# A change to a kernel

A Trainium2 kernel in raw Bass. Each change is traced through the code before it is run; then its result is given, and at the end why.

## The inputs

From the reference program:

~~~python
D_MODEL = 1024
BATCH = 1
SEQ = 256
DEPTH = 2
GRID_W = 64
CTX_LEN = 256
HEAD_DIM = 64
NORM_EPS = 1e-6
POOL_WIDTH = D_MODEL // 4
POOL_WINDOWS = (2, 4, 8, 16)
POOL_GROUP = POOL_WIDTH // 4
GLA_WIDTH = D_MODEL // 4
GLA_DK = 64
GLA_DV = 64
GLA_HEADS = GLA_WIDTH // GLA_DV
GLA_GATE_RANK = 16
GLA_GATE_NORM = 16.0
GLA_CHUNK = 64
ATTN_WIDTH = D_MODEL // 2
ATTN_Q_HEADS = ATTN_WIDTH // HEAD_DIM
ATTN_KV_HEADS = ATTN_Q_HEADS // 4
ATTN_KV_WIDTH = ATTN_KV_HEADS * HEAD_DIM
Q_BLOCK = 128
ROPE_THETA = 10000.0
MLP_HIDDEN = 4 * D_MODEL
IN_SIZES = (POOL_WIDTH,
            GLA_HEADS * GLA_DK, GLA_HEADS * GLA_DK,
            GLA_WIDTH, GLA_WIDTH,
            GLA_GATE_RANK, GLA_GATE_RANK,
            ATTN_WIDTH, ATTN_KV_WIDTH, ATTN_KV_WIDTH)
IN_WIDTH = sum(IN_SIZES)
MIX_WIDTH = POOL_WIDTH + GLA_WIDTH + ATTN_WIDTH
N_MIXERS = 2
RMS_EPS = 1e-6
L2_EPS = 1e-6
GDN_HEADS = 8
GDN_DK = 128
GDN_DV = 128
GDN_CONV = 4
GDN_CHUNK = 64
N_DIL_GROUPS = 3
def setup_inputs(seed=0):
    out = dict(first_inputs(seed))
    for name, value in second_inputs(seed + 1).items():
        if name != "x":
            out[name + "_2"] = value
    return out
def setup_inputs(seed=0):
    import zlib
    import numpy as np
    out = dict(_drawn_inputs(seed))
    spreads = {}
    factors = {'g_mix': 2.881,
     'b_gate': 7.24,
     'g_gla': 7.588,
     'g_q': 8.0,
     'g_k': 8.0,
     'norm_mix_2': 4.828,
     'norm_ffn_2': 5.134,
     'gdn_norm_w_2': 8.0,
     'dil_q_norm_2': 23.267,
     'dil_k_norm_2': 21.939}
    for name, (base, spread) in spreads.items():
        noise = np.random.default_rng([zlib.crc32(name.encode()), seed]).standard_normal(out[name].shape)
        drawn = base * np.exp(spread * noise) if base else spread * noise
        out[name] = __import__('jax').numpy.asarray(drawn.astype(out[name].dtype))
    for name, factor in factors.items():
        out[name] = (out[name] * factor).astype(out[name].dtype)
    return out
~~~

## The kernel

This version passes the check below. Parts that the changes do not touch are left out, as marked.

~~~python
from contextlib import ExitStack
import numpy as np
import concourse.bass as bass
from concourse import mybir
F32 = mybir.dt.float32
F32R = mybir.dt.float32r
U8 = mybir.dt.uint8
ALU = mybir.AluOpType
ACT = mybir.ActivationFunctionType
AX = mybir.AxisListType
D = 1024
UW = 2080
HID = 4096
FFH = 2816
EPS = 1e-6
NRAW = 3
# ... lines 17 to 31 left out
    def then_inc(self, signal, *keys):
        by = signal.up(keys)
        if self.ins is not None:
            self.ins.then_inc(signal.sem, by)
# ... lines 36 to 40 left out
    def wait_ge(self, signal, key):
        if self.eng is None:
            return
        v = signal.at[key]
        if self.held.get(signal, 0) < v:
            self.held[signal] = v
            self.eng.wait_ge(signal.sem, v)
    def matmul(self, o, l, r, start, stop):
        return Made(None if self.eng is None else self.eng.matmul(o, l, r, start=start, stop=stop))
# ... lines 50 to 55 left out
    def act(self, o, i, f, **k):
        return Made(None if self.eng is None else self.eng.activation(o, i, f, **k))
    def copy(self, o, i):
        return Made(None if self.eng is None else self.eng.tensor_copy(o, i))
    def tt(self, o, a, b, op):
        return Made(None if self.eng is None else self.eng.tensor_tensor(o, a, b, op))
    def ts(self, o, a, s1, s2, op0, op1=None):
        if self.eng is None:
            return Made(None)
        if s2 is None:
            return Made(self.eng.tensor_scalar(o, a, s1, None, op0))
        return Made(self.eng.tensor_scalar(o, a, s1, s2, op0, op1))
    def stt(self, o, a, s, b, op0, op1):
        return Made(None if self.eng is None else self.eng.scalar_tensor_tensor(o, a, s, b, op0, op1))
# ... lines 70 to 77 left out
    def dma(self, o, i):
        return Made(None if self.eng is None else self.eng.dma_start(o, i))
# ... lines 80 to 89 left out
        self.aps, self.bank, self.before, self.had = aps, {}, {}, {}
# ... lines 91 to 93 left out
        self.had[b] = key
# ... lines 95 to 102 left out
def weave(*streams):
    live = [[0.0, 1.0 / n, g] for g, n in streams]
    while live:
        x = min(live, key=lambda y: y[0])
        x[0] += x[1]
        if next(x[2], live) is live:
            live = [y for y in live if y is not x]
def run(*streams):
    for g in streams:
        for _ in g:
            pass
# ... lines 114 to 117 left out
def h4(ap):
    return ap.rearrange("p (h n) -> p h n", h=4)
def program(nc, T, out):
    ctx = ExitStack()
    with ctx:
# ... lines 123 to 129 left out
        AR = sb("AR", 15360)
        ARr = alias("ARR", 15360, F32R, ar0)
# ... lines 132 to 145 left out
        XR = sb("XR", 4096)
        XN = sb("XN", 2048)
# ... lines 148 to 152 left out
        KZ = sb("KZ", 1024)
        banks = Banks([ctx.enter_context(nc.psum_tensor(f"ps{i}", [128, 512], F32))[:, :] for i in range(8)])
        gring, ring, oring, aring, lring, pring = [Ring(0) for _ in range(6)]
        XRt = XR[:, :].rearrange("p (t d) -> p t d", t=4)
        XNb = [XN[:, 0:1024], XN[:, 1024:2048]]
# ... lines 158 to 163 left out
        def small(n):
            a = at[0]
            at[0] += n
            assert at[0] <= 1744
            return SM[:, a:a + n]
        NH = small(32)
# ... lines 170 to 178 left out
        ALD = small(16)
        WP = small(256).rearrange("p (l a d) -> p l a d", l=2, a=2)
        ecol = small(8)
        s_pj = [small(8) for _ in range(4)]
# ... lines 183 to 188 stand in the diff
        s_go = [small(4) for _ in range(4)]
        s_dau = small(24)
# ... lines 191 to 201 left out
        ld_c, ld_id, ld_x, ld_ctx, ld_small, ld_wg, ld_cf, ld_mu, ld_gf, ld_row, ld_di, ld_lm, ld_xr, st_out = [
# ... lines 203 to 209 left out
        act_tn, pool_tn, dve_tn, pe_tn = [signal(n) for n in ("norm_act", "norm_rstd", "norm_dve", "norm_turn")]
# ... lines 211 to 214 left out
        pe_ga, act_ga, dve_ga, dve_rs, pool_rs = [signal(n) for n in ("gate_pe", "gate_act", "gate_dve", "res_dve", "res_pool")]
        act_hd, pool_hd, dve_hd = [signal(n) for n in ("hid_act", "hid_pool", "hid_dve")]
# ... lines 217 to 219 left out
        pe, act, dve, pool, sp = [Engine() for _ in range(5)]
        def wait_free(key):
            had = banks.before.get(key)
            if had is None or pe.eng is None:
                return
            for s in signals:
                if ("free", had) in s.at:
                    pe.wait_ge(s, ("free", had))
                    return
# ... lines 229 to 236 stand in the diff
                if split:
                    split_tiles.append(t)
# ... lines 239 to 250 left out
        def load_weights():
            for t in tiles:
                if t.i >= NRAW:
                    had = tiles[t.i - NRAW]
# ... lines 255 to 275 left out
        def act_splits(now):
            while due(act.j, now):
                t = split_tiles[act.j]
                had = held(t)
                for h, a, b in halves_of(t):
                    act.wait_ge(w_land[t.i % NRAW], t.i)
                    if had is not None:
                        act.wait_ge(pe_gemm, ("used", had.i))
                    act.act(t.hi[:, a:b], t.raw[:, a:b], ACT.Copy).then_inc(act_w, ("hi", t.i, h))
                act.j += 1
        def dve_splits(now):
            while due(dve.j, now):
                t = split_tiles[dve.j]
                for h, a, b in halves_of(t):
                    dve.wait_ge(act_w, ("hi", t.i, h))
                    dve.tt(t.lo[:, a:b], t.raw[:, a:b], t.hi[:, a:b].bitcast(F32), ALU.subtract).then_inc(dve_w, ("lo", t.i, h))
                dve.j += 1
        def spec(name, idx, k0, nk, c0, n):
# ... lines 294 to 301 stand in the diff
                hi, lo = t.of(t.hi), t.of(t.lo)
                if c == 0:
                    banks.take((key, ti), r)
                    wait_free((key, ti))
                o = banks.of((key, ti))[:, 0:n]
                for k in range(t.nk):
                    kk = t.k0 - ws[0][2] + k
                    pe.wait_ge(dve_w, ("lo", t.i, 2 * k // t.nk))
                    need(kk, ti)
                    lh, ll = lhs(kk, ti)
                    m = pe.matmul3(o, lh, ll, hi[:, k, :], lo[:, k, :], kk == 0, kk == nk - 1)
                said = [("used", t.i)] if ti == tls[-1] else []
                if c == len(ws) - 1:
                    said.append(("acc", key, ti))
# ... lines 316 to 331 stand in the diff
                yield
        def pool_rows(key, ws, tls, evac=None):
            for c, w in enumerate(ws):
                for ti in tls:
# ... lines 336 to 413 left out
        def block(t, ti):
            wide = t in ("in0", "mlp0", "in1", "mlp1")
            c = ti if wide else ti - 2
            n = 512 if wide else 256
            return THv(n), TLv(n), slice(128 * c, 128 * c + 128)
        def act_square(t, ti, c, junk=None):
            said = ("sq", t, ti, c)
            if junk is None:
                o = XNb[ti % 2][:, 512 * c:512 * c + 512]
            else:
                if act.squared:
# ... lines 425 to 437 stand in the diff
            dve.wait_ge(pool_tn, ("rstd", t, ti))
            if had is not None:
                dve.wait_ge(pe_tn, ("turn", t, had, 1))
                if row is None:
                    dve.wait_ge(dve_tn, ("lo", t, had, 1))
            xb, s = XNb[ti % 2], s_tn[ti][:, 0:1]
            if row is None:
                dve.ts(xb, XRt[:, ti, :], s, None, ALU.mult).then_inc(dve_tn, ("xn", t, ti))
            else:
                dve.stt(xb, XRt[:, ti, :], s, row, ALU.mult, ALU.mult).then_inc(dve_tn, ("xn", t, ti))
        def pe_norm(t, ti, r=ring):
            xb = XNb[ti % 2]
            for h in range(2):
                key = ("tn", t, ti, h)
                b = banks.take(key, r)
                wait_free(key)
                pe.wait_ge(dve_tn, ("xn", t, ti))
                for i in range(4):
                    k = 4 * h + i
                    m = pe.transpose(b[:, 128 * i:128 * i + 128], xb[:, 128 * k:128 * k + 128], IDN)
                m.then_inc(pe_tn, ("turn", t, ti, h))
        def act_turned(t, ti, modulated):
            hi, _, cs = block(t, ti)
            xb = XNb[ti % 2]
            for h in range(2):
                ks = slice(4 * h, 4 * h + 4)
# ... lines 464 to 469 left out
                if h == 0:
# ... lines 471 to 474 left out
                    m.then_inc(act_tn, ("free", ("tn", t, ti, 0)), ("gain", t, ti))
                    act.wait_ge(act_tn, ("gain", t, ti))
                else:
                    act.wait_ge(dve_tn, ("gain", t, ti))
                act.act(hi[:, ks, cs], h4(xb[:, 512 * h:512 * h + 512]), ACT.Copy).then_inc(act_tn, ("hi", t, ti, h))
        def dve_turned(t, ti, modulated):
            hi, lo, cs = block(t, ti)
            xb = XNb[ti % 2]
            if modulated:
                g, sh, done = gain_of(t, ti)
                b = banks.of(("tn", t, ti, 1))
                dve.wait_ge(pe_tn, ("turn", t, ti, 1))
                dve.wait_ge(dve_mod, done)
                for i in range(4):
# ... lines 489 to 503 stand in the diff
                hi, lo, cs = block(t, ti)
                return hi[:, k, cs], lo[:, k, cs]
            return lhs
# ... lines 507 to 597 left out
        def pool_start():
            pool.memset(NH, -0.5).then_inc(pool_c, "nh")
            pool.wait_ge(dve_c, "wz")
            for l in range(2):
                for d in range(2):
                    pool.dma(WG[16 * d:16 * d + 16, l, 256 * d:256 * d + 256], T["w_gate"][l, d]).then_inc(ld_wg, "all")
# ... lines 604 to 609 stand in the diff
        GQT, GKT = [x[:, 0:2, :] for x in GLAQK], [x[:, 2:4, :] for x in GLAQK]
# ... lines 611 to 629 left out
        TLSQ = ((0, 1), (2, 3))
# ... lines 631 to 636 left out
        PSTEPS = [[(n, c, ti) for sq in sqs for n in names_of(l, sq) for c in range(2) for ti in TLSQ[sq]] for l, sqs in PASSES]
# ... lines 638 to 1386 left out
        def pool_gla(l, sq):
# ... lines 1388 to 1425 left out
            pool.tt(s, s, NH[:, 0:8], ALU.pow).then_inc(did, ("rstd", l))
# ... lines 1427 to 1432 left out
        def gla_waits(engine, l, sq):
            if sq == 0:
                engine.wait_ge(dve_tn, ("xn", f"in{l}", 3 if l == 0 else 1))
                engine.wait_ge(act_tn, ("sq", f"in{l}", 3 if l == 0 else 1, 1))
        def per(l):
            return 8 if l == 0 else 16
        def parts(l):
            return 32 // per(l)
# ... lines 1441 to 1453 stand in the diff
                 (0, 1): (6400, 8448, [AR[:, 10496 + 512 * i:11008 + 512 * i] for i in range(5)], AR[:, 13056:14080]),
                 (1, 1): (0, 4096, [AR[:, 8192 + 512 * i:8704 + 512 * i] for i in range(10)], AR[:, 13312:14336])}
        def hidden(l, sq):
            return [ARr[:, o:o + 256 * per(l)].rearrange("p (f t) -> p f t", t=256) for o in PLACE[l, sq][0:2]]
        TMPS = {}
        for l_, sq_ in PLACE:
            TMPS[l_, sq_] = [("r", l_, "o", c, ti) for c in range(2) for ti in TLSQ[sq_]]
            for hc in range(parts(l_)):
                TMPS[l_, sq_] += [("u", l_, sq_, hc, c) for c in range(per(l_) // 2)]
                TMPS[l_, sq_] += [("r", l_, hc, c, ti) for c in range(2) for ti in TLSQ[sq_]]
# ... lines 1464 to 1474 stand in the diff
            wait_free(key)
# ... lines 1476 to 1490 left out
        def gate_wait(engine, l, sq, jj):
            if jj == 0:
                engine.wait_ge(pe_gl[sq], ("turn", l))
                engine.wait_ge(dve_mx, ("at", l, 2 * sq + 1))
            else:
                engine.wait_ge(dve_rs, ("mul", ("r", l, "o", 1, 2 * sq + 1)))
        GATES = {("rows", "o", 0, 0, 1): (0, 0), ("rows", "o", 0, 1, 0): (0, 1), ("up", 0, 1, 0): (1, 0), ("up", 0, 1, 1): (1, 1)}
        def dve_residual(l, sq, stage, c, ti):
            key, gkey = ("r", l, stage, c, ti), ("rows", l, sq, stage, c)
            jj = 0 if stage == "o" else 1
            wait_tmp(dve, l, sq, key)
            dve.wait_ge(*((act_ga, ("gate", l, jj, sq, 0)) if c == 0 else (dve_ga, ("gate", l, jj, sq, 1))))
# ... lines 1503 to 1510 stand in the diff
                pool.wait_ge(ld_xr, ("rows", sq))
# ... lines 1512 to 1518 stand in the diff
        def pe_close(t, sq, j, r):
            if j >= 2:
                pe_norm(t, TLSQ[sq][j - 2], r)
        def act_close(t, sq, j):
            ti = TLSQ[sq][j % 2]
            if j < 2:
                act.wait_ge(*sum_of(t, ti, 1))
                act_square(t, ti, 1)
            else:
                act_turned(t, ti, True)
        def act_first(t, sq, i):
            ti = TLSQ[sq][i]
            act.wait_ge(*sum_of(t, ti, 0))
            if (t, sq) == ("mlp0", 1):
                act.wait_ge(pe_tn, ("turn", "in1", i, 1))
# ... lines 1534 to 1546 stand in the diff
                yield
        def act_next(sq):
            for i in range(2):
                act_first("in1", sq, i)
# ... lines 1551 to 1561 left out
        def pe_cols_half(key, t, f, nt, cs, need):
            hi, lo = t.of(t.hi), t.of(t.lo)
# ... lines 1564 to 1569 left out
            for k in range(8):
                pe.wait_ge(dve_w, ("lo", t.i, k // 4))
# ... lines 1572 to 1578 left out
        def dve_halves(signal, o, key, f, *said):
            b = banks.of((key, f))
            dve.wait_ge(pe_gemm, ("acc", key, f))
            dve.reduce(o, b.rearrange("p (s t) -> p t s", s=2), ALU.add).then_inc(signal, ("free", (key, f)), *said)
# ... lines 1583 to 1589 stand in the diff
            return tile_of["w_up", (l, sq), 0, 128 * per(l) * hc + 256 * c]
        def up_parts(l, sq, hc, c):
            return ("u", l, sq, hc, c), *[x[:, 2 * c:2 * c + 2, :].rearrange("p f t -> p (f t)") for x in hidden(l, sq)]
        def dve_upsum(l, sq, hc, c, f):
# ... lines 1594 to 1596 left out
        def act_up(l, sq, hc, c):
            key, hi, _ = up_parts(l, sq, hc, c)
            t = tmp(l, sq, key)
            act.wait_ge(dve_hd, ("sum", key, 1))
# ... lines 1601 to 1610 left out
        def dve_up(l, sq, hc, c):
            key, hi, lo = up_parts(l, sq, hc, c)
# ... lines 1613 to 1615 left out
        def rows_spec(l, sq, stage, c):
            if stage == "o":
                return spec("w_out", (l, sq), 0, 8, 512 * c, 512)
            return spec("w_down", (l, sq), per(l) * stage, per(l), 512 * c, 512)
        def rows_tile(l, sq, stage, c, k):
            w = rows_spec(l, sq, stage, c)[k]
            return tile_of[w[0], w[1], w[2], w[4]]
        def pe_sums_of(l, sq, stage, c):
            def mixed(k, ti):
                cs = slice(128 * ti, 128 * ti + 128)
                return MH[:, k, cs], ML[:, k, cs]
            def mix_need(k, ti):
                if k < 2:
                    pe.wait_ge(dve_mx, ("pool", l, sq))
                elif k < 4:
                    pe.wait_ge(dve_gl[sq], ("lo", l))
# ... lines 1632 to 1634 left out
                return [x[:, k, 128 * (ti % 2):128 * (ti % 2) + 128] for x in hidden(l, sq)]
# ... lines 1636 to 1642 stand in the diff
            return w, (w[1], w[2], w[4]) if done else None
        def pe_work(l, sq):
            for s in range(len(WORK[l]) + AFTER):
# ... lines 1646 to 1652 left out
                elif w[0] == "norm":
                    pe_close(f"mlp{l}", sq, w[1], gring)
                if w in GATES:
                    pe_gate(l, sq, *GATES[w])
                yield
# ... lines 1658 to 1670 stand in the diff
                w, _ = step_of(l, s - 1)
# ... lines 1672 to 1674 left out
        def pool_work(l, sq):
            for s in range(len(WORK[l]) + AFTER):
                w, done = step_of(l, s - 1)
                if done:
                    pool_residual(l, sq, done[0], done[1], 2 * sq + done[2])
# ... lines 1680 to 1686 stand in the diff
            for s in range(len(WORK[l]) + AFTER):
# ... lines 1688 to 1691 left out
                if w in GATES and GATES[w][1] == 1:
# ... lines 1693 to 1703 stand in the diff
                    dve_up(l, sq, *w[1:3])
                yield
        TLS = (2, 3)
        GF = AR[:, 14336:15360]
        ROW = KZ[:, :]
        ROWS_OF = {"gdn": ("norm_mix_2", 0), "ffn0": ("norm_ffn_2", 0), "dil": ("norm_mix_2", 1), "ffn1": ("norm_ffn_2", 1)}
        def pool_row(t):
            n, l = ROWS_OF[t]
            pool.dma(ROW, T[n][l, :].partition_broadcast(128)).then_inc(ld_row, t)
        def dve_row(t, ti, had=None):
# ... lines 1714 to 1762 stand in the diff
        def dve_add(t, gkey, c, ti):
            xs = XRt[:, ti, 512 * c:512 * c + 512]
            dve.wait_ge(pe_gemm, ("acc", gkey, ti))
            if t == "ffn0":
# ... lines 1767 to 1778 stand in the diff
            def second(ti):
# ... lines 1780 to 1799 stand in the diff
        ZS = AR[:, 6144:8192].rearrange("p (t n) -> p t n", t=2)
# ... lines 1801 to 1819 left out
        def pe_ab():
            t = use("gdn_w_in_2", 0, 0, 8, 4096, 16, own=(JKR[:, 0:128], JKR[:, 128:256]))
            hi, lo = t.of(t.hi), t.of(t.lo)
# ... lines 1823 to 2371 left out
        def pe_chunks():
# ... lines 2373 to 2397 left out
            pe_output(2)
            pe_output(3)
# ... lines 2400 to 2411 stand in the diff
            act.wait_ge(pe_op, ("val", gi))
            act.act(VN[gi], banks.of(("val", gi)), ACT.Copy).then_inc(act_op, ("free", ("val", gi)), ("vn", gi))
        def act_output(gi):
            act.wait_ge(pe_op, ("out", gi))
            act.act(VBb[gi], banks.of(("out", gi)), ACT.Square).then_inc(act_op, ("sq", gi))
        def act_outturn(gi):
# ... lines 2418 to 2420 left out
            act.act(OH[:, 4 * hg:4 * hg + 4, 128 * ch:128 * ch + 128], h4(banks.of(("ot", gi))), ACT.Copy).then_inc(act_op, ("oh", gi))
# ... lines 2422 to 2487 left out
        def gdn_lhs(k, ti):
            cs = slice(128 * ti - 256, 128 * ti - 128)
            return OH[:, k, cs], OL[:, k, cs]
        def gdn_need(k, ti):
            pe.wait_ge(dve_op, ("ol", 2 * (ti - 2) + k // 4))
        GDN_OUT = [spec("gdn_w_out_2", 0, 0, 8, 512 * c, 512) for c in range(2)]
        def gdn(k, rest, inv):
# ... lines 2495 to 2497 left out
        def pe_gdn():
            gdn(pe_l2(8), pe_rest(), pe_inverses())
            pe_chunks()
            pe_gdnout()
# ... lines 2502 to 2512 stand in the diff
            pool.wait_ge(dve_op, ("qk", 3))
            pool.dma(PMD[:, 0:1536], T["di"]).then_inc(ld_di, "di")
            pool.wait_ge(dve_tn, ("xn", "gdn", 3))
            pool_row("ffn0")
# ... lines 2517 to 2519 left out
        def fd_spec(l):
            return [spec("ffn_w_out_2", l, 0, 22, 512 * c, 512) for c in range(2)]
        def pe_ffn(l, t):
            def need(k):
# ... lines 2524 to 2530 left out
            def lhs(k, ti):
                cs = slice(128 * ti - 256, 128 * ti - 128)
# ... lines 2533 to 2538 left out
        def act_ffn(l, t):
            def rounded(c):
                _, tb, hi, _ = ffn_parts(c)
                act.wait_ge(pool_hd, ("fm", l, c))
                act.act(hi, tb, ACT.Copy).then_inc(act_hd, ("fh", l, c))
            for c in range(11):
                ta = ffn_parts(c)[0]
                act_splits(tile_of["ffn_w_in_2", l, 0, 256 * c])
                if c >= 1:
                    rounded(c - 1)
                act.wait_ge(dve_hd, ("sum", l, c, 0, 1))
# ... lines 2550 to 2556 stand in the diff
                pool.wait_ge(act_hd, ("fs", l, c))
                pool.wait_ge(dve_hd, ("sum", l, c, 1, 1))
                pool.tt(tb, ta, tb, ALU.mult).then_inc(pool_hd, ("fm", l, c))
        def dve_ffn(l, t):
            def rest(c):
                _, tb, hi, lo = ffn_parts(c)
                dve.wait_ge(act_hd, ("fh", l, c))
                dve.tt(lo, tb, hi.bitcast(F32), ALU.subtract).then_inc(dve_hd, ("f", l, c))
            for c in range(11):
                for x, o in enumerate(ffn_parts(c)[0:2]):
# ... lines 2567 to 2569 left out
                    if c >= 4:
                        dve.wait_ge(*((pool_hd, ("fm", l, c - 4)) if x == 0 else (dve_hd, ("f", l, c - 4))))
# ... lines 2572 to 2578 stand in the diff
        LG = [[X2[i][:, 768 * v:768 * v + 768] for v in range(2)] for i in range(2)]
# ... lines 2580 to 2595 left out
        def pe_dproject():
            for s in range(len(DSTEPS) + LAG):
                if s < len(DSTEPS):
# ... lines 2599 to 2604 stand in the diff
                    b = banks.take(("dt", x, ti), ring)
# ... lines 2606 to 2612 left out
        def act_dproject():
            act.wait_ge(pe_gemm, ("acc", (("fd", 0), 1), 3))
            for s in range(len(DSTEPS) + LAG):
                if s < len(DSTEPS):
# ... lines 2617 to 2620 left out
                    if c == 1 and kind == "qk":
                        n, had, _ = nrm_of(x, ti)
# ... lines 2623 to 2834 left out
        def part(g, n):
            for _ in range(n):
                next(g, None)
                yield
# ... lines 2839 to 2851 left out
        def common_order(project, attention, pooling, gla, mods, work, close):
# ... lines 2853 to 2862 left out
            weave((part(w, 8 + NORM_PARTS), 8 + NORM_PARTS), (mods(range(10, 12)), 4), (part(gb, 8), 8),
                  (pl, 1))
            weave((w, working(0) - 8 - NORM_PARTS), (chain(slow(gb), slow(attention(0, 1))), 2 * (GLA[0, 1] - 8 + ATTENTION)),
                  (mods(range(12, 16)), 8))
            yield
            w, p = work(0, 1), project(1)
            weave((part(w, 8), 8), (close(0, lring), NORM_PARTS))
            weave((part(w, NORM_PARTS), NORM_PARTS), (part(p, 12), 12))
            weave((w, working(0) - 8 - NORM_PARTS), (chain(p, slow(gla(1, 0))), 20 + LAG), (mods(range(16, 22)), 12))
            yield
            run(close(1, gring))
# ... lines 2874 to 2948 left out
        def pool_program():
# ... lines 2950 to 2967 left out
            pool.dma(GF, T["g_final"].partition_broadcast(128)).then_inc(ld_gf, "gf")
# ... lines 2969 to 2971 left out
            pool.wait_ge(dve_tn, ("xn", "ffn0", 3))
# ... lines 2973 to 2976 left out
            pool.wait_ge(dve_tn, ("xn", "dil", 3))
            pool_row("ffn1")
            pool_out("ffn1")
            pool_ffn(1)
# ... lines 2981 to 2990 stand in the diff
        dve_program()
# ... lines 2992 to 2995 left out
        banks.had = {}
# ... lines 2997 to 3043 left out
        lo, hi = np.clip(t - w // 2, 0, 255), np.clip(t + w // 2 - 1, 0, 255)
# ... lines 3045 to 3049 left out
    for g, (span, dil) in enumerate(((128, 1), (128, 4), (128, 16))):
# ... lines 3051 to 3074 left out
~~~

## The check

Each version is built for the chip and then run in the instruction-level simulator with its race detector on. The run must end, and the outputs must be finite and agree with the reference within bounds. A version can fail by a data race, a semaphore race, a deadlock, NaN or inf, wrong values, a read of memory that it has not written, or a refusal by the build. The simulator fills memory that was never written with NaN and refuses most reads of bytes that still belong to an earlier tile.

## Change 1, to the kernel above

~~~diff
--- before.py
+++ after.py
@@ -183,6 +183,7 @@
         s_at = [small(24) for _ in range(2)]
         s_tn = [small(2) for _ in range(4)]
         s_xg = [small(2) for _ in range(2)]
+        s_ep = [small(2) for _ in range(2)]
         s_gl = [small(8) for _ in range(2)]
         s_l2 = [small(16) for _ in range(2)]
         s_dg = small(16)
@@ -229,8 +230,10 @@
             raise KeyError(had)
         tiles, split_tiles, tile_of = [], [], {}
         turns = [0]
+        OWN = {("dil_w_in_2", 0, 0, 0): (ARr[:, 11264:13312], ARr[:, 13312:15360])}
         def use(name, idx, k0, nk, c0, n, split=True, own=None):
             key = (name, idx, k0, c0)
+            own = own or OWN.get(key)
             if key not in tile_of:
                 t = Tile(len(tiles), len(split_tiles) if split else None, *key[:3], nk, c0, n)
                 tiles.append(t)
@@ -294,8 +297,8 @@
             return [(name, idx, k, min(4, k0 + nk - k), c0, n) for k in range(k0, k0 + nk, 4)]
         def row_steps(ws, tls, apart):
             steps = [((c, w), ti) for c, w in enumerate(ws) for ti in tls]
-            return sorted(steps, key=lambda s: s[1]) if apart else steps
-        def pe_rows(key, ws, tls, lhs, need, r=gring, apart=False):
+            return sorted(steps, key=lambda s: s[1] if s[0][0] >= len(ws) - apart else -1)
+        def pe_rows(key, ws, tls, lhs, need, r=gring, apart=0):
             n, nk = ws[0][5], sum(w[3] for w in ws)
             for (c, w), ti in row_steps(ws, tls, apart):
                 t = use(*w)
@@ -316,16 +319,18 @@
                 if said:
                     m.then_inc(pe_gemm, *said)
                 yield
-        def act_rows(key, ws, tls, evac=None, apart=False):
+        def splits_at(ws, tls, c, ti, at_end):
+            return ti == tls[0] if at_end is None or c < len(ws) - 1 else at_end and ti == tls[-1]
+        def act_rows(key, ws, tls, evac=None, apart=0, at_end=None):
             for (c, w), ti in row_steps(ws, tls, apart):
-                if ti == tls[0]:
+                if splits_at(ws, tls, c, ti, at_end):
                     act_splits(tile_of[w[0], w[1], w[2], w[4]])
                 if c == len(ws) - 1 and evac:
                     evac(ti)
                 yield
-        def dve_rows(key, ws, tls, evac=None, apart=False):
+        def dve_rows(key, ws, tls, evac=None, apart=0, at_end=None):
             for (c, w), ti in row_steps(ws, tls, apart):
-                if ti == tls[0]:
+                if splits_at(ws, tls, c, ti, at_end):
                     dve_splits(tile_of[w[0], w[1], w[2], w[4]])
                 if c == len(ws) - 1 and evac:
                     evac(ti)
@@ -425,13 +430,16 @@
                     act.wait_ge(act_tn, act.squared)
                 act.squared = said
                 o = banks.aps[junk]
-            act.act(o, XRt[:, ti, 512 * c:512 * c + 512], ACT.Square, accum_out=s_tn[ti][:, c:c + 1]).then_inc(act_tn, said)
+            act.act(o, XRt[:, ti, 512 * c:512 * c + 512], ACT.Square, scale=1.0 / 32, accum_out=s_tn[ti][:, c:c + 1]).then_inc(act_tn, said)
+        def pool_first(t, ti):
+            s = s_tn[ti]
+            pool.wait_ge(act_tn, ("sq", t, ti, 0))
+            pool.ts(s[:, 0:1], s[:, 0:1], EPS, None, ALU.add).then_inc(pool_tn, ("eps", t, ti))
         def pool_rstd(t, ti):
             s = s_tn[ti]
             pool.wait_ge(act_tn, ("sq", t, ti, 1))
-            pool.tt(s[:, 0:1], s[:, 0:1], s[:, 1:2], ALU.add).then_inc(pool_tn, ("sum", t, ti))
-            pool.wait_ge(pool_tn, ("sum", t, ti))
-            pool.ts(s[:, 0:1], s[:, 0:1], 1.0 / D, EPS, ALU.mult, ALU.add).then_inc(pool_tn, ("mean", t, ti))
+            pool.wait_ge(pool_tn, ("eps", t, ti))
+            pool.tt(s[:, 0:1], s[:, 0:1], s[:, 1:2], ALU.add).then_inc(pool_tn, ("mean", t, ti))
             pool.wait_ge(pool_tn, ("mean", t, ti))
             pool.tt(s[:, 0:1], s[:, 0:1], NH[:, 0:1], ALU.pow).then_inc(pool_tn, ("rstd", t, ti))
         def dve_norm(t, ti, had=None, row=None):
@@ -489,15 +497,26 @@
                     k = 4 + i
                     m = dve.ts(xb[:, 128 * k:128 * k + 128], b[:, 128 * i:128 * i + 128], g[:, k:k + 1], sh[:, k:k + 1], ALU.mult, ALU.add)
                 m.then_inc(dve_tn, ("free", ("tn", t, ti, 1)), ("gain", t, ti))
-            for h in range(2):
+            for h in range(2 * (not by_pool(t, ti))):
                 ks = slice(4 * h, 4 * h + 4)
                 v = h4(xb[:, 512 * h:512 * h + 512]) if modulated else h4(banks.of(("tn", t, ti, h)))
                 dve.wait_ge(act_tn, ("hi", t, ti, h))
                 dve.tt(lo[:, ks, cs], v, hi[:, ks, cs].bitcast(F32), ALU.subtract).then_inc(
                     dve_tn, ("lo", t, ti, h), *([] if modulated else [("free", ("tn", t, ti, h))]))
+        def by_pool(t, ti):
+            return t in ("mlp0", "mlp1") and ti % 2 == 0
+        def pool_turned(t, ti):
+            hi, lo, cs = block(t, ti)
+            for h in range(2):
+                ks = slice(4 * h, 4 * h + 4)
+                pool.wait_ge(act_tn, ("hi", t, ti, h))
+                pool.tt(lo[:, ks, cs], h4(XNb[ti % 2][:, 512 * h:512 * h + 512]), hi[:, ks, cs].bitcast(F32), ALU.subtract).then_inc(
+                    pool_tn, ("lo", t, ti, h))
+        def lo_wait(engine, t, ti, h):
+            engine.wait_ge(pool_tn if by_pool(t, ti) else dve_tn, ("lo", t, ti, h))
         def normed(t):
             def need(k, ti):
-                pe.wait_ge(dve_tn, ("lo", t, ti, k // 4))
+                lo_wait(pe, t, ti, k // 4)
             return need
         def rows_of(t):
             def lhs(k, ti):
@@ -604,6 +623,7 @@
                     pool.dma(WG[32:33, l, 256 * d:256 * d + 256], T["b_gate"][l, d:d + 1, :]).then_inc(ld_wg, "all")
             pool.wait_ge(pool_c, "nh")
             for ti in range(4):
+                pool_first("in0", ti)
                 pool_rstd("in0", ti)
         QT = [AR[:, o:o + 1024].rearrange("p (a t) -> p a t", a=4) for o in (0, 6400)]
         GLAQK = [AR[:, o:o + 1024].rearrange("p (y t) -> p y t", y=4) for o in (1024, 7424)]
@@ -1441,13 +1461,16 @@
         def chunks_of(l, stage):
             return 2 if stage == "o" else per(l) // 4
         NORM_PARTS = 4
+        def at_last(l, w):
+            return l == 1 and w[0:3] == ("rows", 1, 1) and w[3] >= 2
         WORK = []
         for l_ in range(2):
-            w = [("rows", "o", c, k, i) for c in range(2) for k in range(2) for i in range(2)]
+            w = [("rows", "o", 0, k, i) for k in range(2) for i in range(2)] + [("rows", "o", 1, k, i) for i in range(2) for k in range(2)]
             w += [("norm", j) for j in range(NORM_PARTS)]
             for hc in range(parts(l_)):
                 w += [("up", hc, c, f) for c in range(per(l_) // 2) for f in range(2)]
-                w += [("rows", hc, c, k, i) for c in range(2) for k in range(chunks_of(l_, hc)) for i in range(2)]
+                r = [("rows", hc, c, k, i) for c in range(2) for k in range(chunks_of(l_, hc)) for i in range(2)]
+                w += sorted(r, key=lambda s: s[4] if at_last(l_, s) else -1)
             WORK.append(w)
         AFTER = 3
         PLACE = {(0, 0): (0, 2048, [AR[:, 4096 + 512 * i:4608 + 512 * i] for i in range(4)], XR[:, 2048:3072]),
@@ -1464,11 +1487,13 @@
         def tmp(l, sq, key):
             at = PLACE[l, sq][2]
             return at[TMPS[l, sq].index(key) % len(at)]
+        def added(key):
+            return dve_rs if key[2:4] == ("o", 1) or key[1:4] == (1, 1, 1) else pool_rs
         def wait_tmp(engine, l, sq, key):
             i = TMPS[l, sq].index(key) - len(PLACE[l, sq][2])
             if i >= 0:
                 had = TMPS[l, sq][i]
-                engine.wait_ge(*((pool_rs, ("add", had)) if had[0] == "r" else (dve_hd, ("lo", had))))
+                engine.wait_ge(*((added(had), ("add", had)) if had[0] == "r" else (dve_hd, ("lo", had))))
         def pe_gate(l, sq, jj, hf):
             key = ("gate", l, jj, sq, hf)
             b = banks.take(key, ring)
@@ -1503,8 +1528,16 @@
             dve.wait_ge(pe_gemm, ("acc", gkey, ti))
             dve.tt(tmp(l, sq, key), banks.of((gkey, ti)), PLACE[l, sq][3][:, 512 * c:512 * c + 512], ALU.mult).then_inc(
                 dve_rs, ("free", (gkey, ti)), ("mul", key))
+            if added(key) is dve_rs:
+                xs = XRt[:, ti, 512 * c:512 * c + 512]
+                dve.wait_ge(dve_rs, ("mul", key))
+                if (stage, l) == ("o", 0):
+                    dve.wait_ge(ld_xr, ("rows", sq))
+                dve.tt(xs, xs, tmp(l, sq, key), ALU.add).then_inc(dve_rs, ("add", key))
         def pool_residual(l, sq, stage, c, ti):
             key = ("r", l, stage, c, ti)
+            if added(key) is dve_rs:
+                return
             xs = XRt[:, ti, 512 * c:512 * c + 512]
             pool.wait_ge(dve_rs, ("mul", key))
             if (stage, l) == ("o", 0):
@@ -1512,7 +1545,8 @@
             pool.tt(xs, xs, tmp(l, sq, key), ALU.add).then_inc(pool_rs, ("add", key))
         def sum_of(t, ti, c):
             if t in ("mlp0", "mlp1"):
-                return pool_rs, ("add", ("r", int(t[3]), "o", c, ti))
+                key = ("r", int(t[3]), "o", c, ti)
+                return added(key), ("add", key)
             if t == "in1":
                 return pool_rs, ("add", ("r", 0, parts(0) - 1, c, ti))
             return dve_rs, ("x", t, c, ti)
@@ -1534,13 +1568,20 @@
                 act.wait_ge(dve_tn, ("lo", "in1", i, 1))
             act_square(t, ti, 0)
         def dve_close(t, sq, j):
+            if j == 2 and t != "in1":
+                dve_turned(t, TLSQ[sq][0], True)
             if 1 <= j <= 2:
                 dve_norm(t, TLSQ[sq][j - 1])
-            if j >= 2:
+            if j == 2 and t == "in1" or j == 3:
                 dve_turned(t, TLSQ[sq][j - 2], True)
         def pool_close(t, sq, j):
+            if j == 0 and t == "in1":
+                for ti in TLSQ[sq]:
+                    pool_first(t, ti)
             if j < 2:
                 pool_rstd(t, TLSQ[sq][j])
+            if j >= 2 and by_pool(t, TLSQ[sq][j - 2]):
+                pool_turned(t, TLSQ[sq][j - 2])
         def pe_next(sq, r):
             for j in range(NORM_PARTS):
                 pe_close("in1", sq, j, r)
@@ -1583,7 +1624,7 @@
         def pe_up(l, sq, hc, c, f):
             def need(k):
                 for ti in TLSQ[sq]:
-                    pe.wait_ge(dve_tn, ("lo", f"mlp{l}", ti, k // 4))
+                    lo_wait(pe, f"mlp{l}", ti, k // 4)
             t = use("w_up", (l, sq), 0, 8, 128 * per(l) * hc + 256 * c, 256)
             pe_cols_half(("up", l, sq, hc, c), t, f, 512, slice(256 * sq, 256 * sq + 256), need)
         def up_tile(l, sq, hc, c):
@@ -1636,7 +1677,7 @@
             def hid_need(k, ti):
                 pe.wait_ge(dve_hd, ("lo", ("u", l, sq, stage, k // 2)))
             lhs, need = (mixed, mix_need) if stage == "o" else (hid, hid_need)
-            return pe_rows(("rows", l, sq, stage, c), rows_spec(l, sq, stage, c), TLSQ[sq], lhs, need)
+            return pe_rows(("rows", l, sq, stage, c), rows_spec(l, sq, stage, c), TLSQ[sq], lhs, need, apart=2 * ((stage, c) == ("o", 1) or (l, stage, c) == (1, 1, 1)))
         def step_of(l, s):
             w = WORK[l][s] if 0 <= s < len(WORK[l]) else ("",)
             done = w[0] == "rows" and w[3] == chunks_of(l, w[1]) - 1
@@ -1658,13 +1699,26 @@
         def act_work(l, sq):
             for s in range(len(WORK[l]) + AFTER):
                 w, _ = step_of(l, s)
-                if w[0] == "rows" and w[4] == 0:
+                if w[0:3] == ("rows", "o", 1):
+                    if w[3:] == (0, 0):
+                        act_splits(rows_tile(l, sq, *w[1:4]))
+                    elif w[3:] == (1, 1):
+                        act_close(f"mlp{l}", sq, 0)
+                        act_splits(rows_tile(l, sq, *w[1:4]))
+                    else:
+                        act_first(f"mlp{l}", sq, w[4])
+                elif at_last(l, w):
+                    if w[3] == 2:
+                        act_sums_of_last(0, 2 + w[4])
+                    elif w[4] == 1:
+                        act_sums_of_last(1, 2)
+                    if w[3] - 2 == w[4]:
+                        act_splits(rows_tile(l, sq, *w[1:4]))
+                elif w[0] == "rows" and w[4] == 0:
                     act_splits(rows_tile(l, sq, *w[1:4]))
                 elif w[0] == "up" and w[3] == 0:
                     act_splits(up_tile(l, sq, *w[1:3]))
-                if w[0:2] == ("rows", "o") and w[2:4] == (1, 1):
-                    act_first(f"mlp{l}", sq, w[4])
-                if w[0] == "norm":
+                if w[0] == "norm" and w[1] > 0:
                     act_close(f"mlp{l}", sq, w[1])
                 if w in GATES and GATES[w][1] == 0:
                     act_gate(l, sq, GATES[w][0])
@@ -1680,7 +1734,15 @@
                 if w[0] == "up" and w[3] == 1:
                     pool_up(l, sq, *w[1:3])
                 w, _ = step_of(l, s)
-                if w[0] == "norm":
+                if at_last(l, w) and w[3] == 2:
+                    pool_first_of_last(2 + w[4])
+                if w == ("rows", 1, 1, 3, 1) and l == 1:
+                    pool_rstd_of_last(2)
+                if w[0:3] == ("rows", "o", 1) and w[3] != w[4]:
+                    pool_first(f"mlp{l}", 2 * sq + w[4])
+                if w == ("rows", "o", 1, 1, 1):
+                    pool_close(f"mlp{l}", sq, 0)
+                if w[0] == "norm" and w[1] > 0:
                     pool_close(f"mlp{l}", sq, w[1])
                 yield
         def dve_work(l, sq):
@@ -1693,11 +1755,23 @@
                     dve_gate(l, sq, GATES[w][0])
                 if done:
                     dve_residual(l, sq, done[0], done[1], 2 * sq + done[2])
-                if w[0] == "rows" and w[4] == 0:
+                if w == ("rows", "o", 1, 1, 1):
+                    dve_close(f"mlp{l}", sq, 1)
+                    dve_splits(rows_tile(l, sq, *w[1:4]))
+                elif at_last(l, w):
+                    if w[3] == 2:
+                        dve_last_row(0, 2 + w[4])
+                    if w[3:] == (2, 1):
+                        dve_last_row(1, 2)
+                    if w[3:] == (3, 1):
+                        dve_last_norm(2)
+                    if w[3] - 2 == w[4]:
+                        dve_splits(rows_tile(l, sq, *w[1:4]))
+                elif w[0] == "rows" and w[4] == 0 and w[1:4] != ("o", 1, 1):
                     dve_splits(rows_tile(l, sq, *w[1:4]))
                 elif w[0] == "up" and w[3] == 0:
                     dve_splits(up_tile(l, sq, *w[1:3]))
-                if w[0] == "norm":
+                if w[0] == "norm" and w[1] > 1:
                     dve_close(f"mlp{l}", sq, w[1])
                 w, _ = step_of(l, s - 2)
                 if w[0] == "up" and w[3] == 1:
@@ -1714,49 +1788,62 @@
             dve.wait_ge(ld_row, t)
             dve_norm(t, ti, had, ROW)
         XG = PMD[:, :].rearrange("p (t d) -> p t d", t=2)
+        def act_sums_of_last(c, ti):
+            cs = slice(512 * c, 512 * c + 512)
+            key = ("r", 1, 1, c, ti)
+            act.wait_ge(added(key), ("add", key))
+            act_square("fin", ti, c, 7)
+            act.wait_ge(dve_rs, ("xg", c, ti))
+            act.act(XNb[ti % 2][:, cs], XG[:, ti - 2, cs], ACT.Square, scale=1.0 / 32, accum_out=s_xg[ti - 2][:, c:c + 1]).then_inc(
+                act_tn, ("sq", "gdn", ti, c))
         def act_final():
-            for c in range(2):
-                for ti in TLS:
-                    act.wait_ge(pool_rs, ("add", ("r", 1, 1, c, ti)))
-                    act_square("fin", ti, c, 7)
-                    act.wait_ge(dve_rs, ("xg", c, ti))
-                    act.act(XNb[ti % 2][:, 512 * c:512 * c + 512], XG[:, ti - 2, 512 * c:512 * c + 512], ACT.Square,
-                            accum_out=s_xg[ti - 2][:, c:c + 1]).then_inc(act_tn, ("sq", "gdn", ti, c))
+            act_sums_of_last(1, 3)
             for ti in TLS:
                 act_turned("gdn", ti, False)
+        def pool_first_of_last(ti):
+            s, g = s_tn[ti], s_xg[ti - 2]
+            pool.wait_ge(act_tn, ("sq", "gdn", ti, 0))
+            pool.ts(s[:, 0:1], s[:, 0:1], EPS, None, ALU.add).then_inc(pool_tn, ("eps", "fin", ti))
+            pool.wait_ge(pool_tn, ("eps", "fin", ti))
+            pool.ts(s_ep[ti - 2][:, 0:1], s[:, 0:1], EPS, None, ALU.mult).then_inc(pool_tn, ("eps2", "fin", ti))
+            pool.wait_ge(pool_tn, ("eps2", "fin", ti))
+            pool.tt(g[:, 0:1], g[:, 0:1], s_ep[ti - 2][:, 0:1], ALU.add).then_inc(pool_tn, ("half", "fin", ti))
+        def pool_rstd_of_last(ti):
+            s, g, e = s_tn[ti], s_xg[ti - 2], s_ep[ti - 2]
+            pool.wait_ge(act_tn, ("sq", "fin", ti, 1))
+            pool.wait_ge(pool_tn, ("half", "fin", ti))
+            pool.ts(e[:, 1:2], s[:, 1:2], EPS, None, ALU.mult).then_inc(pool_tn, ("eps3", "fin", ti))
+            pool.wait_ge(pool_tn, ("eps3", "fin", ti))
+            pool.tt(g[:, 0:1], g[:, 0:1], e[:, 1:2], ALU.add).then_inc(pool_tn, ("most", "fin", ti))
+            pool.wait_ge(act_tn, ("sq", "gdn", ti, 1))
+            pool.wait_ge(pool_tn, ("most", "fin", ti))
+            pool.tt(g[:, 0:1], g[:, 0:1], g[:, 1:2], ALU.add).then_inc(pool_tn, ("mean", "gdn", ti))
+            pool.wait_ge(pool_tn, ("mean", "gdn", ti))
+            pool.tt(g[:, 0:1], g[:, 0:1], NH[:, 0:1], ALU.pow).then_inc(pool_tn, ("rstd", "gdn", ti))
         def pool_final():
-            for ti in TLS:
-                s, g = s_tn[ti], s_xg[ti - 2]
-                pool.wait_ge(act_tn, ("sq", "gdn", ti, 1))
-                pool.tt(s[:, 0:1], s[:, 0:1], s[:, 1:2], ALU.add)
-                pool.tt(g[:, 0:1], g[:, 0:1], g[:, 1:2], ALU.add).then_inc(pool_tn, ("sum", "fin", ti))
-                pool.wait_ge(pool_tn, ("sum", "fin", ti))
-                pool.ts(s[:, 0:1], s[:, 0:1], 1.0 / D, EPS, ALU.mult, ALU.add)
-                pool.ts(g[:, 0:1], g[:, 0:1], 1.0 / D, None, ALU.mult).then_inc(pool_tn, ("mean", "fin", ti))
-                pool.wait_ge(pool_tn, ("mean", "fin", ti))
-                pool.ts(s[:, 1:2], s[:, 0:1], EPS, None, ALU.mult).then_inc(pool_tn, ("eps", "fin", ti))
-                pool.wait_ge(pool_tn, ("eps", "fin", ti))
-                pool.tt(g[:, 0:1], g[:, 0:1], s[:, 1:2], ALU.add).then_inc(pool_tn, ("mean", "gdn", ti))
-                pool.wait_ge(pool_tn, ("mean", "gdn", ti))
-                pool.tt(g[:, 0:1], g[:, 0:1], NH[:, 0:1], ALU.pow).then_inc(pool_tn, ("rstd", "gdn", ti))
+            pool_rstd_of_last(3)
             for ti in TLS:
                 s = s_tn[ti]
+                pool.tt(s[:, 0:1], s[:, 0:1], s[:, 1:2], ALU.add).then_inc(pool_tn, ("mean", "fin", ti))
+                pool.wait_ge(pool_tn, ("mean", "fin", ti))
                 pool.tt(s[:, 0:1], s[:, 0:1], NH[:, 0:1], ALU.pow).then_inc(pool_tn, ("rstd", "fin", ti))
                 pool.wait_ge(pool_tn, ("rstd", "fin", ti))
                 pool.ts(XRt[:, ti, :], XG[:, ti - 2, :], s[:, 0:1], None, ALU.mult).then_inc(pool_tn, ("xr", ti))
+        def dve_last_row(c, ti):
+            cs = slice(512 * c, 512 * c + 512)
+            key = ("r", 1, 1, c, ti)
+            dve.wait_ge(ld_gf, "gf")
+            dve.wait_ge(added(key), ("add", key))
+            dve.tt(XG[:, ti - 2, cs], XRt[:, ti, cs], GF[:, cs], ALU.mult).then_inc(dve_rs, ("xg", c, ti))
+        def dve_last_norm(ti):
+            dve.wait_ge(ld_row, "gdn")
+            dve.wait_ge(pool_tn, ("rstd", "gdn", ti))
+            dve.stt(XNb[ti % 2], XG[:, ti - 2, :], s_xg[ti - 2][:, 0:1], ROW, ALU.mult, ALU.mult).then_inc(dve_tn, ("xn", "gdn", ti))
         def dve_final():
-            dve.wait_ge(ld_gf, "gf")
-            for c in range(2):
-                for ti in TLS:
-                    cs = slice(512 * c, 512 * c + 512)
-                    dve.wait_ge(pool_rs, ("add", ("r", 1, 1, c, ti)))
-                    dve.tt(XG[:, ti - 2, cs], XRt[:, ti, cs], GF[:, cs], ALU.mult).then_inc(dve_rs, ("xg", c, ti))
-            dve.wait_ge(ld_row, "gdn")
-            for ti in TLS:
-                dve.wait_ge(pool_tn, ("rstd", "gdn", ti))
-                dve.stt(XNb[ti % 2], XG[:, ti - 2, :], s_xg[ti - 2][:, 0:1], ROW, ALU.mult, ALU.mult).then_inc(dve_tn, ("xn", "gdn", ti))
-            for ti in TLS:
-                dve_turned("gdn", ti, False)
+            dve_last_row(1, 3)
+            dve_turned("gdn", 2, False)
+            dve_last_norm(3)
+            dve_turned("gdn", 3, False)
         def pe_final():
             for ti in TLS:
                 pe_norm("gdn", ti)
@@ -1767,12 +1854,13 @@
                 dve.wait_ge(pool_tn, ("xr", ti))
             dve.tt(xs, xs, banks.of((gkey, ti)), ALU.add).then_inc(dve_rs, ("free", (gkey, ti)), ("x", t, c, ti))
         def pe_out(gkey, specs, lhs, need, t):
-            for c in range(2):
-                run(pe_rows((gkey, c), specs[c], TLS, lhs, need))
+            run(pe_rows((gkey, 0), specs[0], TLS, lhs, need))
+            run(pe_rows((gkey, 1), specs[1], TLS, lhs, need, apart=2))
             if t:
-                for ti in TLS:
-                    pe_norm(t, ti)
-        def act_out(gkey, specs, t, apart=False):
+                pe_norm(t, 2)
+            if t and t != "dil":
+                pe_norm(t, 3)
+        def act_out(gkey, specs, t, apart=0, at_end=None):
             def first(ti):
                 act.wait_ge(dve_rs, ("x", t, 0, ti))
                 act_square(t, ti, 0, 7)
@@ -1780,20 +1868,27 @@
                 act.wait_ge(dve_rs, ("x", t, 1, ti))
                 act_square(t, ti, 1, 7)
             run(act_rows((gkey, 0), specs[0], TLS, first if t else None, apart))
-            run(act_rows((gkey, 1), specs[1], TLS, second if t else None))
+            run(act_rows((gkey, 1), specs[1], TLS, second if t else None, 2, at_end))
             if t:
                 for ti in TLS:
                     act_turned(t, ti, False)
-        def dve_out(gkey, specs, t, apart=False):
+        def dve_out(gkey, specs, t, apart=0, at_end=None):
+            def second(ti):
+                dve_add(t or "end", (gkey, 1), 1, ti)
+                if at_end is not None and t and ti == 2:
+                    dve_row(t, 2)
             run(dve_rows((gkey, 0), specs[0], TLS, lambda ti: dve_add(t or "end", (gkey, 0), 0, ti), apart))
-            run(dve_rows((gkey, 1), specs[1], TLS, lambda ti: dve_add(t or "end", (gkey, 1), 1, ti)))
+            run(dve_rows((gkey, 1), specs[1], TLS, second, 2, at_end))
+            if t:
+                if at_end is None:
+                    dve_row(t, 2)
+                dve_turned(t, 2, False)
+                dve_row(t, 3)
+                dve_turned(t, 3, False)
+        def pool_out(t):
             if t:
                 for ti in TLS:
-                    dve_row(t, ti)
-                for ti in TLS:
-                    dve_turned(t, ti, False)
-        def pool_out(t):
-            if t:
+                    pool_first(t, ti)
                 for ti in TLS:
                     pool_rstd(t, ti)
         QKV = AR[:, 0:6144].rearrange("p (c t) -> p c t", c=24)
@@ -2400,12 +2495,12 @@
             pe_outturn(0)
             pe_outturn(1)
         def pe_gdnout():
-            g = pe_rows(("go", 0), GDN_OUT[0], TLS, gdn_lhs, gdn_need, apart=True)
+            g = pe_rows(("go", 0), GDN_OUT[0], TLS, gdn_lhs, gdn_need, apart=2)
             advance(g, 2)
             pe_outturn(2)
             pe_outturn(3)
             run(g)
-            run(pe_rows(("go", 1), GDN_OUT[1], TLS, gdn_lhs, gdn_need))
+            run(pe_rows(("go", 1), GDN_OUT[1], TLS, gdn_lhs, gdn_need, apart=2))
             for ti in TLS:
                 pe_norm("ffn0", ti)
         def act_value(gi):
@@ -2502,11 +2597,11 @@
         def act_gdn():
             gdn(act_l2(8), act_rest(), act_inverses())
             act_chunks()
-            act_out("go", GDN_OUT, "ffn0", True)
+            act_out("go", GDN_OUT, "ffn0", 2, True)
         def dve_gdn():
             gdn(dve_l2(8, 1.0), dve_rest(), dve_inverses())
             dve_chunks()
-            dve_out("go", GDN_OUT, "ffn0", True)
+            dve_out("go", GDN_OUT, "ffn0", 2, True)
         def pool_gdn():
             gdn(pool_l2(8), pool_rest(), pool_inverses())
             pool_chunks()
@@ -2550,7 +2645,7 @@
                 act.act(ta, ta, ACT.Silu).then_inc(act_hd, ("fs", l, c))
                 act_splits(tile_of["ffn_w_in_2", l, 0, FFH + 256 * c])
             rounded(10)
-            act_out(("fd", l), fd_spec(l), t)
+            act_out(("fd", l), fd_spec(l), t, at_end=False)
         def pool_ffn(l):
             for c in range(11):
                 ta, tb, _, _ = ffn_parts(c)
@@ -2572,7 +2667,7 @@
                     for f in range(2):
                         dve_halves(dve_hd, o[:, 256 * f:256 * f + 256], ("f", l, c, x), f, ("sum", l, c, x, f))
             rest(10)
-            dve_out(("fd", l), fd_spec(l), t)
+            dve_out(("fd", l), fd_spec(l), t, at_end=False)
         QTd, KTd = [AR[:, 3072 * i:3072 * i + 3072].rearrange("p (c t) -> p c t", c=12) for i in range(2)]
         VD = AR[:, 6144:9216].rearrange("p (t n) -> p t n", t=2)
         NRM = [AR[:, 9216 + 512 * i:9728 + 512 * i] for i in range(4)]
@@ -2599,6 +2694,8 @@
                     kind, x, c, ti = DSTEPS[s]
                     if c == 0 and ti == 2:
                         g = pe_rows(("d" + kind, x), d_spec(kind, x), TLS, rows_of("dil"), normed("dil"))
+                    if s == 1:
+                        pe_norm("dil", 3)
                     next(g)
                 if (r := d_given(s - LAG)) and r[0] == "qk":
                     x, ti = r[1], r[3]
@@ -2981,10 +3078,11 @@
         def sp_program():
             sp_start()
             load_weights()
-            for ti in TLS:
-                for c in range(2):
+            for c in range(2):
+                for ti in TLS:
+                    cs = slice(512 * c, 512 * c + 512)
                     sp.wait_ge(dve_rs, ("x", "end", c, ti))
-                sp.dma(out[0, 128 * ti - 256:128 * ti - 128, :], XRt[:, ti, :]).then_inc(st_out, "end")
+                    sp.dma(out[0, 128 * ti - 256:128 * ti - 128, cs], XRt[:, ti, cs]).then_inc(st_out, "end")
             sp.wait_ge(st_out, "end")
         pe_program()
         act_program()
~~~

### Trace

1. The hunks, in order.
 - `s_ep`: 4 new SM columns.
 - `OWN`: hi/lo of the first `dil_w_in_2` tile placed in AR 11264:15360.
 - `row_steps`/`pe_rows`: `apart` becomes the count of last chunks sorted by tile.
 - `splits_at`: `at_end` chooses whether and when the last chunk's split call is made.
 - `act_square` gains `scale=1.0 / 32`; `pool_first` adds EPS; `pool_rstd` shrinks.
 - `by_pool`, `pool_turned`, `lo_wait`: the lo half of even mlp tiles moves to the pool engine.
 - `pool_start`: `pool_first` added for in0.
 - `WORK`: "o" column half 1 is ordered tile-first, and layer 1's last chunks likewise.
 - `added`, `wait_tmp`, residuals, `sum_of`: some adds move to the vector engine.
 - `dve_close`, `pool_close`, `pe_up`, `pe_sums_of`: order and waits.
 - `act_work`, `pool_work`, `dve_work`: squares and splits change step.
 - `*_final`, `*_out`, `pe_gdnout`, ffn callers, `pe_dproject`, `sp_program`: final norm, tile-wise output, late `pe_norm("dil", 3)`, split stores.

2. Norm arithmetic. Square of x/32 summed over 1024 columns is the mean square. `pool_first` adds EPS to column 0, and `pool_rstd` waits on ("eps", t, ti), adds column 1 and takes the power. In0, in1 (`pool_close` j == 0), mlp (`pool_work`) and `pool_out` each call `pool_first` before `pool_rstd`. The fused final norm computes mean(xg²) + EPS·(mean(x²)+EPS) in three adds, as before. The values agree.

3. Does `at_last` fire for a sequence half that never has tiles 2 and 3? `PLACE` holds (0,0), (0,1) and (1,1) only, so layer 1 works with sq = 1 alone, and `TLSQ[1]` is (2, 3). `parts(1)` = 2 and `chunks_of(1, 1)` = 4, so k = 2, 3 are the last chunks. `WORK` gives (2,0), (3,0), (2,1), (3,1), the same as `pe_rows` with `apart=2` over four chunks. Closed.

4. Pool-written lo. `pool_turned` waits ("hi", t, ti, h) on `act_tn`; for h = 1 that hi itself follows ("gain", t, ti), and for h = 0 it follows the ACT gain. It reads and writes SBUF only, legal for that engine. PE readers go through `lo_wait`, which picks `pool_tn` for the same tiles. The next writer of that XNb half waits for sums that come after PE's up products. Closed.

5. Moved adds. `added` picks `dve_rs` for stage "o", c = 1 and for (1, 1, 1). `dve_residual` waits ("mul", key), then adds; `pool_residual` returns for those keys; `wait_tmp` and `sum_of` ask `added`. Names match on both sides.

6. Splits delayed to the end. PE's "o", c = 1 order is (k0,i0), (k1,i0), (k0,i1), (k1,i1), while `act_splits` for the k1 tile is called at (1, 1). Does PE starve at (k1,i0)? `while due(act.j, now)` decides how far ahead a call goes, and the lines of `due` are left out. If a call also covers a later tile, this holds together. No verdict is rested on it. The late `pe_norm("dil", 3)` depends on the same unseen lines: PE's dil step 0 needs tile 0 split before ACT reaches `act_turned("dil", 3)`.

7. The moved `act_first`. Formerly it ran at `w[2:4] == (1, 1)`, steps 6 (i = 0) and 7 (i = 1) of `WORK`. Now half c = 1 occupies steps 4..7 as (k,i) = (0,0), (1,0), (0,1), (1,1). `act_work` sends (0,0) to a split, (1,1) to `act_close`, and the others to `act_first(..., w[4])`: i = 0 at step 5, i = 1 at step 6. Each is one step earlier.

8. What does `act_first` wait for in ("mlp0", 1)? The sum of tile 2 + i, then `("turn", "in1", i, 1)` on `pe_tn`, then `("lo", "in1", i, 1)` on `dve_tn`, because the square overwrites XNb[ti % 2]. For i = 1 the lo comes from `dve_turned("in1", 1, True)`, which is not `by_pool` and waits `act_tn` ("hi", "in1", 1, 1). That hi is written by ACT itself in `act_turned("in1", 1, True)`, called from `act_close` with j = 3.

9. Where does ACT issue that relative to step 6? `common_order` has, unchanged, `weave((part(w, 8), 8), (close(0, lring), NORM_PARTS))`, weights 1/8 and 1/4, with ties going to the first stream since `min` returns the first minimum. By hand (w time, close time after each):
 - w0 (.125, 0), c0 (.125, .25), w1 (.25, .25), w2 (.375, .25), c1 (.375, .5);
 - w3 (.5, .5), w4 (.625, .5), c2 (.625, .75), w5 (.75, .75);
 - tie at .75: w6 (.875, .75), then c3 (.875, 1.0), then w7.
 All values are exact binary fractions, so no rounding alters the ties.

10. Step 5 (i = 0) falls after c2, where ACT's `act_turned("in1", 0)` and the vector engine's `dve_turned("in1", 0)` were issued; that wait can be met. Step 6 (i = 1) falls before c3. So ACT's stream holds the wait for ("lo", "in1", 1, 1) ahead of its own ("hi", "in1", 1, 1). The old schedule put i = 1 at w7, just after c3, and i = 0 at w6, after c2, so it had exactly enough room.

11. Could the wait be met another way? `Engine.wait_ge` waits for the count `signal.at[key]`, and skips only if a count at least as high was already held. Nothing printed on ACT before this point waits for an in1 tile 1 lo, only for tile 0's lo and gain. The count on `dve_tn` rises in the vector engine's order, and its increment for this lo comes after a wait on ACT's hi. The Trainium skill's PSUM page states that the ScalarE and VectorE queues are strict FIFO, so a later ACT hi cannot pass the blocked instruction. PE's turn of in1 tile 1 also lies at c3, but PE could reach it; the lo is the link that cannot be met. The body of `act_next` after its two `act_first` calls is left out; `pe_next` shows one `*_close` per j in `range(NORM_PARTS)`, and the weave's weight is that same number, so j = 3 is the fourth part.

12. Remaining places. The split stores in `sp_program` wait for their own ("x", "end", c, ti) and store only the matching 512 columns. AR 11264:15360 for the dil tile is written by ACT only once it has waited for first-half ffn output sums, which follow the last ffn temporaries. Neither gives an earlier failure.

13. Weighing. The cycle ACT (lo of in1 tile 1) → vector engine → ACT (hi of in1 tile 1) follows from program order and is met on every schedule, in layer 0's second half, well before the final norm or the dil changes. The forecast is a stop with engines waiting for ever; the main reserve is the unseen yield layout of `act_next`.

Verdict before the run: it deadlocks (chance of passing: 12 in 100).

### Result

The version deadlocked.

~~~text
DeadlockException: Deadlock detected!
simulate(): machine quiescent with 28 timeline(s) still parked — deadlock:
  core 0 I-11539: parked on SemWait { wait: SyncWait { sync_type: semaphore, id: 129, ant_name: Some("norm_dve"), wait_mode: sem_ge_imm, wait_value: Some(30), wait_reg: None }, receive_overhead_ns: 8 }
  core 0 I-14315: parked on SemWait { wait: SyncWait { sync_type: semaphore, id: 127, ant_name: Some("norm_act"), wait_mode: sem_ge_imm, wait_value: Some(41), wait_reg: None }, receive_overhead_ns: 7 }
[cut]
~~~

## Trying a fix

Steps 8 to 10 found it. `norm_dve` 30 is likely ("lo", "in1", 1, 1), awaited by `act_first` at w6. `norm_act` 41 is likely the hi for h = 0, awaited by `dve_turned` in c3. Tile 1's square must follow c3; moving it to w7, with its pool reader, leaves the weave alone.

~~~diff
--- before.py
+++ after.py
@@ -1704,8 +1704,9 @@
                         act_splits(rows_tile(l, sq, *w[1:4]))
                     elif w[3:] == (1, 1):
+                        act_first(f"mlp{l}", sq, 1)
                         act_close(f"mlp{l}", sq, 0)
                         act_splits(rows_tile(l, sq, *w[1:4]))
-                    else:
-                        act_first(f"mlp{l}", sq, w[4])
+                    elif w[3:] == (1, 0):
+                        act_first(f"mlp{l}", sq, 0)
                 elif at_last(l, w):
                     if w[3] == 2:
@@ -1739,5 +1740,5 @@
                 if w == ("rows", 1, 1, 3, 1) and l == 1:
                     pool_rstd_of_last(2)
-                if w[0:3] == ("rows", "o", 1) and w[3] != w[4]:
+                if w[0:3] == ("rows", "o", 1) and w[3] == 1:
                     pool_first(f"mlp{l}", 2 * sq + w[4])
                 if w == ("rows", "o", 1, 1, 1):
~~~

ACT reaches the w7 square after its own hi in c3, so the vector engine can produce the lo. Pool adds EPS to tile 3 at w7 too, so it does not block woven work before ACT gets there. No bank order, count or space changes. The reserve is a hidden second fault: `dve_last_row` now waits `ld_gf` inside layer 1's work, the place of its load in `pool_program` is not visible, and the delayed splits rest on `due`. Chance of passing: 72 in 100.

The patched version passed the check.

The run confirms that the cycle is gone in the simulator and that the `ld_gf` and `due` reserves cause no stop there; it was not run on a chip. The patch cures the fault, but it also moves the i = 1 square and its EPS add to step 7 in the halves where `act_first` has no in1 wait, giving up that earlier start. "Tile 1's square" is tile 3's square, written over in1 tile 1's buffer. The hunk in `pool_work` was not tested alone, and the named cycle does not need it: for `in1` with j = 3 `pool_close` issues nothing, so in that weave it holds back no pool work between w6 and w7.

The two names that the try called likely agree with a count of the increments, taking one for each `then_inc` and all four in0 tiles as modulated. `norm_dve`: 16 for in0, 6 for the mlp0 tiles 0 and 1, of which tile 0's lo is the pool engine's, and 8 for the in1 tiles 0 and 1, the last of them ("lo", "in1", 1, 1), make 30. `norm_act`: 20 for in0, 10 for the mlp0 tiles, 4 in1 squares, 3 for in1 tile 0's turn, the 2 squares at w5 and w6, then the gain and the h = 0 hi of in1 tile 1, make 41.

## Why change 1 failed

A wait can be met only if nothing that feeds it lies behind it on the waiting engine's own queue. Here the wait is `act.wait_ge(dve_tn, ("lo", "in1", i, 1))`, which guards the square over XNb[1], while the hi that feeds that lo is ACT's own instruction in c3. Before the change, w7 came just after c3 and protected it. A chip would hang too: the Trainium skill's PSUM page calls the ScalarE queue strict FIFO.

The trace in hindsight. The forecast was right. Step 9 decided it, with steps 7 and 8: the hand-run weave puts w6 before c3, and step 10 draws the cycle. The h = 1 hi quoted in step 8 is a later link of the chain; the vector engine stops first at the hi of h = 0. That stop also bears out step 11's word that PE could reach its turn of in1 tile 1, because `dve_turned` waits for that turn before it waits for the hi. In step 2 "in three adds, as before" is false of the number: before the change `g` took two adds, and only the value is as before. Step 12 is false where it has ACT write all of AR 11264:15360: ACT writes the hi half, and the vector engine writes the lo half in `dve_splits`, after a wait for that hi. Step 6 rested on the left-out `due`, step 11 partly on the rest of `act_next`, step 12 on left-out lines about the dil tile. The result settles the reserve about the yield layout, and the patched version keeps the delayed splits and the late `pe_norm("dil", 3)`, so those doubts close for the simulator. No second fault was named and none showed.

To carry over. When a wait moves ahead of other work on its engine's queue, follow back everything that the awaited count needs, through the other engines' waits and the work queued before them. If that chain comes back to an instruction behind the wait on its own queue, the wait can never be met. Where streams are woven, run the weave by hand to learn which of the two is issued first.
